# A change to a kernel

A Trainium2 kernel in Tile for eight cores. Each change is traced through the code before it is run; then its result is given, and at the end why.

## The inputs

From the reference program:

~~~python
D_MODEL = 1024
BATCH = 1
SEQ = 256
DEPTH = 2
HEAD_DIM = 64
Q_BLOCK = 128
GLA_HEADS = 4
GLA_DK = 64
GLA_DV = 128
GLA_GATE_RANK = 16
GLA_GATE_TAU = 16.0
GLA_CHUNK = 64
DSA_HEADS = 8
IDX_HEADS = 8
IDX_DIM = 64
DSA_TOPK_MAX = 256
FOX_HEADS = 8
FORGET_BIAS_MEAN = 2.0
DIL_HEADS = 8
DIL_PATTERNS = ((128, 1), (512, 4), (2048, 16))
REL_BUCKETS = 32
REL_MAX_DIST = 2048
REL_HEADS = 8
D_FF = 2816
N_EXPERTS = 8
TOP_K = 2
D_FF_EXPERT = 3584
ALPHA = (2 * DEPTH) ** 0.25
BETA = (8 * DEPTH) ** -0.25
LN_EPS = 1e-5
AB_SPLITS = (GLA_HEADS * GLA_DK, GLA_HEADS * GLA_DK, GLA_HEADS * GLA_DV, GLA_HEADS * GLA_DV, GLA_GATE_RANK,
             DSA_HEADS * HEAD_DIM, DSA_HEADS * HEAD_DIM, DSA_HEADS * HEAD_DIM,
             IDX_HEADS * IDX_DIM, IDX_DIM, IDX_HEADS)
CD_SPLITS = (FOX_HEADS * HEAD_DIM, FOX_HEADS * HEAD_DIM, FOX_HEADS * HEAD_DIM, FOX_HEADS,
             DIL_HEADS * HEAD_DIM, DIL_HEADS * HEAD_DIM, DIL_HEADS * HEAD_DIM)
W_AB = sum(AB_SPLITS)
def setup_float32(seed: int = 0) -> dict:
    key = jax.random.key(0)
    ks = iter(jax.random.split(key, 32))
    n_e = (DEPTH + 1) // 2
    n_o = DEPTH // 2
    def nrm(shape, scale):
        return jax.random.normal(next(ks), shape, jnp.float32) * scale
    return {
        "x": nrm((BATCH, SEQ, D_MODEL), 1.0),
        "ln_g": 1.0 + nrm((DEPTH, 2, D_MODEL), 0.02),
        "ln_b": nrm((DEPTH, 2, D_MODEL), 0.02),
        "rel_table": nrm((REL_BUCKETS, REL_HEADS), 0.2),
        "w_in_ab": nrm((n_e, D_MODEL, W_AB), D_MODEL ** -0.5),
        "w_gate_a": nrm((n_e, GLA_GATE_RANK, GLA_HEADS * GLA_DK), GLA_GATE_RANK ** -0.5),
        "b_gate_a": nrm((n_e, GLA_HEADS * GLA_DK), 0.1),
        "g_norm_a": 1.0 + nrm((n_e, GLA_DV), 0.02),
        "w_out_ab": nrm((n_e, MIX_AB, D_MODEL), MIX_AB ** -0.5 * BETA),
        "w_in_cd": nrm((n_o, D_MODEL, W_CD), D_MODEL ** -0.5),
        "b_forget": FORGET_BIAS_MEAN + nrm((n_o, FOX_HEADS), 0.1),
        "w_out_cd": nrm((n_o, MIX_CD, D_MODEL), MIX_CD ** -0.5 * BETA),
        "w1_dense": nrm((n_e, D_MODEL, D_FF), D_MODEL ** -0.5),
        "w3_dense": nrm((n_e, D_MODEL, D_FF), D_MODEL ** -0.5),
        "w2_dense": nrm((n_e, D_FF, D_MODEL), D_FF ** -0.5 * BETA),
        "w_router": nrm((n_o, D_MODEL, N_EXPERTS), D_MODEL ** -0.5),
        "w1_moe": nrm((n_o, N_EXPERTS, D_MODEL, D_FF_EXPERT), D_MODEL ** -0.5),
        "w3_moe": nrm((n_o, N_EXPERTS, D_MODEL, D_FF_EXPERT), D_MODEL ** -0.5),
        "w2_moe": nrm((n_o, N_EXPERTS, D_FF_EXPERT, D_MODEL), D_FF_EXPERT ** -0.5 * BETA),
    }
def setup_float32(seed=0):
    import zlib
    import numpy as np
    out = dict(_drawn_inputs(seed))
    spreads = {}
    factors = {'rel_table': 3.055,
     'w_gate_a': 2.686,
     'b_gate_a': 4.65,
     'g_norm_a': 22.365,
     'b_forget': 37.4}
    for name, (base, spread) in spreads.items():
        noise = np.random.default_rng([zlib.crc32(name.encode()), seed]).standard_normal(out[name].shape)
        drawn = base * np.exp(spread * noise) if base else spread * noise
        out[name] = jnp.asarray(drawn.astype(out[name].dtype))
    for name, factor in factors.items():
        out[name] = (out[name] * factor).astype(out[name].dtype)
    return out
def setup_inputs():
    return {k: jnp.asarray(v).astype(jnp.bfloat16) for k, v in setup_float32(0).items()}
~~~

## The kernel

This version passes the check below. Parts that the changes do not touch are left out, as marked.

~~~python
import itertools
import math
import numpy as np
import ml_dtypes
import concourse.bass as bass
from concourse import mybir
DBG = False
AX8 = ("core_a", "core_b", "hbm")
G8 = [list(range(8))]
BF = mybir.dt.bfloat16
F32 = mybir.dt.float32
ACT = mybir.ActivationFunctionType
OP = mybir.AluOpType
AX = mybir.AxisListType
ALPHA = 4.0 ** 0.25
EPS = 1e-5
NEG = -30000.0
ARS = "abs_reciprocal_sqrt_and_small"
def input_shard_spec():
    return {
        "rel_table": (None, AX8),
        "w_gate_a": (None, None, ("core_a", "core_b")),
# ... lines 23 to 32 left out
def rel_bucket(d):
    if d < 16:
        return d
    return min(31, 16 + int(np.float32(np.log(np.float32(d) / np.float32(16))) / np.float32(math.log(128.0)) * np.float32(16)))
def toeplitz_const():
    e = np.zeros((33, 384), np.float32)
    for j in range(384):
        d = 255 - j
        if d < 0:
            e[32, j] = NEG
        else:
            e[rel_bucket(d), j] = 1.0
    return e.astype(ml_dtypes.bfloat16)
def multiplicity_const():
    d = 128 + np.arange(128)[:, None] - np.arange(256)[None, :]
    mult = (d <= 128).astype(np.float32) + (d % 4 == 0) + (d % 16 == 0)
    v = np.where(d < 0, 0.0, np.where(mult == 0, NEG, np.log(np.maximum(mult, 1)))).astype(np.float32)
    hi = v.astype(ml_dtypes.bfloat16)
    lo = (v - hi.astype(np.float32)).astype(ml_dtypes.bfloat16)
    return np.stack([hi, lo], 1)
def kernel(tc, ins, outs):
    nc = tc.nc
    out = outs[0]
    V, S, T, GP = nc.vector, nc.scalar, nc.tensor, nc.gpsimd
    bf16 = ml_dtypes.bfloat16
    ET = mybir.EngineType
# ... lines 59 to 79 left out
    with tc.sbuf_pool(name="sb", bufs=1) as sp, tc.psum_pool(name="ps", bufs=1) as pp:
        def sb(name, shape, dt, off):
            return sp.tile(list(shape), dt, name=name, offset=off)
        def ps(name, bank, shape, dt=F32):
            return pp.tile(list(shape), dt, name=name, offset=bank * 2048)
        class Arena:
            def __init__(self, lo, hi):
                self.o, self.hi = lo, hi
            def __call__(self, name, shape, dt):
                n = 1
                for s in shape[1:]:
                    n *= s
                n *= 4 if dt == F32 else 2
                n = (n + 31) // 32 * 32
                o = self.o
                self.o += n
                assert self.o <= self.hi, (name, self.o, self.hi)
                return sb(name, shape, dt, o)
        def dump(name, t):
            if DBG:
                d = nc.dram_tensor("dbg_" + name, list(t.shape), t.dtype)
                nc.sync.dma_start(out=d[tuple(slice(None) for _ in t.shape)], in_=t)
        gate = [None]
        last = [None]
        def ld(t, src):
            i = nc.sync.dma_start(out=t, in_=src)
            if gate[0] is not None:
                tc.add_manual_dep(i.ins, gate[0].ins.name, mybir.DependencyInfo(mybir.DependencyClass.Sync, mybir.DependencyReason.DATA), reason="load behind send")
                gate[0] = None
            return i
        def kp(ap):
            return ap.rearrange("(k p) c -> p k c", p=128)
        with tc.manual_schedule(engines={ET.SP, ET.Activation, ET.PE, ET.DVE, ET.Pool}):
            BLK = 57344
            CR = 172032
# ... lines 115 to 134 left out
            for q in range(4):
                V.memset(wz[:, q * 128:q * 128 + 128], 0.0)
            V.memset(ones10, 2.0 ** -10)
            V.memset(ones7, 2.0 ** -7)
            for o, src, st, cm, base, cmp, fill in ((ident, ones_b, 1, -1, 0, OP.is_equal, 0.0), (tri_s, ones_b, 1, -1, 0, OP.is_ge, 0.0), (tris, ones_b, 1, -1, 0, OP.is_gt, 0.0),
                                                    (flip, ones_b, 1, 1, -127, OP.is_equal, 0.0), (foxm, wz[:, 0:128], -1, 1, 0, OP.is_ge, NEG)):
                GP.affine_select(out=o, in_=src, pattern=[[st, 128]], channel_multiplier=cm, base=base, compare_op=cmp, fill=fill)
            GP.iota(out=iota, pattern=[[1, 256]], base=1, channel_multiplier=0, allow_small_or_imprecise_dtypes=True)
            combr = ar("combr", [128, 2, 8], BF)
            pickr = ar("pickr", [128, 2, 8], BF)
            recv0 = ar.o
# ... lines 146 to 149 left out
            x2g = ar("x2g", [128, 2, 8, 128], BF)
            recv1 = ar.o
            wA = Arena(0, BLK)
            w1d = wA("w1d", [128, 8, 352], BF)
            w3d = wA("w3d", [128, 8, 352], BF)
            w2d = wA("w2d", [128, 3, 1024], BF)
            wo = wA("wo_ab", [128, 1024], BF)
            xs = wA("xs", [128, 2, 1024], BF)
            wqi = wA("wqi", [128, 8, 584], BF)
            wqk = wA("wqk", [128, 8, 256], BF)
            wv = wA("wv", [128, 8, 192], BF)
            wr = wA("wr", [128, 8, 80], BF)
            wo2 = wA("wo_cd", [128, 1024], BF)
            wcd = wA("wcd", [128, 8, 385], BF)
            wrow = wA("wrow", [8, 1024], BF)
            brow3 = wA("brow3", [1, 1024], BF)
            B1 = Arena(BLK + 4 * 16384, BLK + 7 * 16384 - 2048)
            Bt = Arena(BLK + 7 * 16384 - 2048, BLK + 7 * 16384)
            xoT = Bt("xoT", [128, 8, 32], BF)
            M1 = Bt("M1", [128, 256], BF)
            Lm = Bt("Lm", [128, 2, 256], BF)
            def wcols(off, n):
                return kp(wab[:, bass.ds(off, n)])
            ld(xs[:, 0], ins["x"][0, 0:128, :])
            ld(xs[:, 1], ins["x"][0, 128:256, :])
            rel = B1("rel", [33, 1], BF)
            V.memset(rel[:], 1.0)
            toe = B1("toe", [33, 384], BF)
            ld(toe[:], toe_d[:, :])
            ld(rel[0:32, :], ins["rel_table"][:, :])
            ld(wqi[:, :, 512:584], kp(wab[:, 3600:3672]))
            wg = B1("wg", [80, 64], BF)
            smallb = B1("smallb", [128, 4], BF)
            def wqi_part(q):
                ld(wqi[:, q * 2:q * 2 + 2, 0:512], kp(wab[q * 256:q * 256 + 256, 3088:3600]))
# ... lines 185 to 189 left out
            delta_s = cf[:]
            GP.dma_start(out=cf[:], in_=cf_d[:, :])
            GP.dma_start(out=wg[64:80, :], in_=ins["w_gate_a"][0])
            GP.dma_start(out=smallb[64:128, 0:1], in_=ins["b_gate_a"][0].rearrange("(p o) -> p o", o=1))
            GP.dma_start(out=smallb[0:64, 1:2], in_=ins["g_norm_a"][0].rearrange("(p o) -> p o", o=1))
            caus_s = B1("caus", [32, 256], F32)
            lnrow = B1("lnrow", [64, 128], BF)
# ... lines 197 to 206 left out
            def blk_part(i, which, q):
                ws, nm, o = (w1b, "w1", 0) if which == 1 else (w3b, "w3", 8192)
                if ws[i] is None:
                    ws[i] = sb(f"{nm}b{i}", [128, 8, 512], BF, BLK + i * 16384 + o)
                src = kp(ins[f"{nm}_moe"][0, 0][:, i * 512:(i + 1) * 512])
                k0, k1 = q
                ld(ws[i][:, k0:k1], src[:, k0:k1])
            def w2_part(i, f0, f1):
                if w2c[i] is None:
                    w2c[i] = sb(f"w2c{i}", [128, 28, 256], BF, i * 14336)
                src = kp(ins["w2_moe"][0, 0][:, i * 256:(i + 1) * 256])
                ld(w2c[i][:, f0:f1], src[:, f0:f1])
            w1s, w3s = kp(ins["w1_dense"][0]), kp(ins["w3_dense"][0])
            stream = []
            for t, src in ((w1d, w1s), (w3d, w3s)):
                for h in range(2):
                    stream.append((1.1, lambda t=t, src=src, h=h: ld(t[:, h * 4:h * 4 + 4], src[:, h * 4:h * 4 + 4])))
            for f in range(3):
                stream.append((0.8, lambda f=f: ld(w2d[0:(128, 128, 96)[f], f, :], ins["w2_dense"][0, f * 128:f * 128 + (128, 128, 96)[f], :])))
            for i, o in enumerate((0, 1544, 512, 2056, 1024, 2568)):
                if i == 2:
                    stream.append((0.05, lambda: ld(lnrow[0:32, :], ins["ln_g"].rearrange("l i (m p) -> (l i m) p", p=128))))
                if i == 3:
                    stream.append((0.05, lambda: ld(lnrow[32:64, :], ins["ln_b"].rearrange("l i (m p) -> (l i m) p", p=128))))
                    stream.append((0.4, lambda: ld(Lm[:].rearrange("p a b -> p (a b)"), mul_d[:, :])))
                stream.append((0.73, lambda i=i, o=o: ld(wcd[:, :, i * 64:(i + 1) * 64], kp(wcdi[:, bass.ds(pid * 64 + o, 64)]))))
            stream.append((0.45, lambda: ld(wcd[:, :, 384:385], kp(wcdi[:, bass.ds(pid + 1536, 1)]))))
            stream.append((0.4, lambda: ld(wo2[0:64], ins["w_out_cd"][0, bass.ds(pid * 64, 64), :])))
            stream.append((0.4, lambda: ld(wo2[64:128], ins["w_out_cd"][0, bass.ds(pid * 64 + 512, 64), :])))
            for i in range(7):
                for w in (1, 3):
                    for q, kk in enumerate(((0, 1), (1, 3), (3, 5), (5, 7), (7, 8))):
                        stream.append((0.4 * (kk[1] - kk[0]), lambda i=i, w=w, kk=kk: blk_part(i, w, kk)))
                        if (i, w, q) == (0, 1, 1):
                            stream.append((0.1, lambda: ld(wrow[:], ins["w_router"][0].rearrange("(k p) e -> k (p e)", p=128))))
                        if (i, w, q) == (1, 3, 1):
                            stream.append((0.05, lambda: ld(brow3[:], ins["ln_b"][1, 0:1, :])))
                        if (i, w, q) == (0, 1, 2):
                            stream.append((0.06, lambda: ld(bfg[:], bass.AP(tensor=ins["b_forget"], offset=0, ap=[[0, 128], [1, 1]]))))
                        if (i, w, q) == (1, 1, 1):
                            stream.append((0.06, lambda: ld(oneh[:], oneh_d[bass.ds(pid * 128, 128), :])))
            for i in range(4):
                for f0, f1 in ((0, 7), (7, 14), (14, 21), (21, 28)) if i < 3 else ((0, 7), (7, 14), (14, 21), (21, 25), (25, 28)):
                    stream.append((1.39, lambda i=i, f0=f0, f1=f1: w2_part(i, f0, f1)))
            stream.reverse()
            def win(us):
                while stream and us > 0:
                    d, f = stream.pop()
                    us -= d
                    f()
            V.memset(bias[:, 0:1], EPS)
            V.memset(bias[:, 1:2], 1.0)
            eps_b, one_b = bias[:, 0:1], bias[:, 1:2]
            def layernorm(pool, tag, halves, resid, li, own, own_b, stat_bank, split=False, pre=None, post=None, spaced=False):
                if pre:
                    S.preload_act_table_set(pre)
                z = pool(tag + "z", [128, 8, 32], F32)
                zz = pool(tag + "zz", [128, 2, 8, 32], BF)
                st = ps(tag + "st", stat_bank, [128, 2, 32])
                done = [0, 0]
                def stats(m1):
                    for m in range(done[1], m1):
                        T.matmul(out=st[:], lhsT=ones10, rhs=zz[:, :, m, :], start=(m == 0), stop=(m == 7))
                    done[1] = m1
                lag = []
                for c, y in enumerate(halves):
                    hs = slice(*PCS[c])
                    V.scalar_tensor_tensor(out=z[:, hs], in0=resid[:, hs], scalar=ALPHA, in1=y, op0=OP.mult, op1=OP.add)
                    S.activation(out=zz[:, 1, hs], in_=z[:, hs], func=ACT.Square)
                    lag.append(hs)
                    while len(lag) > (0 if spaced or c == 2 else 1):
                        h = lag.pop(0)
                        V.tensor_copy(out=zz[:, 0, h], in_=z[:, h])
                    if spaced and c:
                        stats(PCS[c - 1][1])
                if spaced:
                    warm(2, 5)
                stats(8)
                sm = pool(tag + "sm", [128, 3, 32], F32)
                V.tensor_copy(out=sm[:, 0], in_=st[:, 0])
                def bc(a):
                    return a.unsqueeze(1).to_broadcast([128, 8, 32])
                mean = sm[:, 0].unsqueeze(1).to_broadcast([128, 4, 32])
                V.tensor_tensor(out=z[:, 0:4], in0=z[:, 0:4], in1=st[:, 0].unsqueeze(1).to_broadcast([128, 4, 32]), op=OP.subtract)
                V.tensor_tensor(out=sm[:, 1], in0=sm[:, 0], in1=sm[:, 0], op=OP.mult)
                V.tensor_tensor(out=z[:, 4:8], in0=z[:, 4:8], in1=mean, op=OP.subtract)
                V.scalar_tensor_tensor(out=sm[:, 1], in0=st[:, 1], scalar=EPS, in1=sm[:, 1], op0=OP.add, op1=OP.subtract)
                S.activation(out=sm[:, 2], in_=sm[:, 1], func=ACT.Abs_reciprocal_sqrt)
                if post:
                    S.preload_act_table_set(post)
                H = (slice(0, 4), slice(4, 8))
                rstd = sm[:, 2].unsqueeze(1).to_broadcast([128, 4, 32])
                for h in H:
                    V.tensor_tensor(out=z[:, h], in0=z[:, h], in1=lngb[:, li * 8 + h.start:li * 8 + h.stop].unsqueeze(2).to_broadcast([128, 4, 32]), op=OP.mult)
                if split and own is not None:
                    zf = pool(tag + "zf", [128, 8, 32], F32)
                    for h in H:
                        V.tensor_tensor(out=zf[:, h], in0=z[:, h], in1=rstd, op=OP.mult)
                for h in H:
                    last[0] = V.tensor_tensor(out=own_b[:, h], in0=z[:, h], in1=rstd, op=OP.mult)
                if split and own is not None:
                    z = zf
                elif own is not None:
                    V.tensor_tensor(out=z[:], in0=z[:], in1=bc(sm[:, 2]), op=OP.mult)
                lb = lngb[:, 32 + li * 8:40 + li * 8].unsqueeze(2).to_broadcast([128, 8, 32])
                def add_shift():
                    V.tensor_tensor(out=own, in0=z[:], in1=lb, op=OP.add)
                return z, add_shift
            PCS = ((0, 4), (4, 6), (6, 8))
            nwarm = [0]
            def warm(n, bank):
                nwarm[0] += 1
                w = ps(f"warm{nwarm[0]}", bank, [128, 512])
                for i in range(n):
                    T.matmul(out=w[:], lhsT=wz[:, 0:128], rhs=wz[:], start=True, stop=True)
            def att_bias(tag, sbank, terms):
                sps = ps(tag + "S", sbank, [128, 384])
                for n, (l, r1, r0) in enumerate(terms):
                    T.matmul(out=sps[:, 384 - r1.shape[1]:384], lhsT=l, rhs=r1, start=(n == 0), stop=False)
                    T.matmul(out=sps[:, 0:128], lhsT=l, rhs=r0, start=False, stop=False)
                return sps
            def att_s(sps, q, k, stop=True):
                T.matmul(out=sps[:, 128:384], lhsT=q[:, 128:256], rhs=k, start=False, stop=False)
                T.matmul(out=sps[:, 0:128], lhsT=q[:, 0:128], rhs=k[:, 0:128], start=False, stop=stop)
            def att_max(pool, tag, sps, add1, add0):
                lg = pool(tag + "lg", [128, 384], F32)
                st = pool(tag + "st", [128, 8], F32)
                pb = pool(tag + "pb", [128, 384], BF)
                for j, a, b, ad in ((1, 128, 384, add1), (0, 0, 128, add0)):
                    V.tensor_tensor_reduce(out=lg[:, a:b], in0=sps[:, a:b], in1=ad, scale=-1.0, scalar=3e38, op0=OP.add, op1=OP.min, accum_out=st[:, j:j + 1])
                    S.activation(out=pb[:, a:b], in_=lg[:, a:b], func=ACT.Exp, bias=st[:, j:j + 1], scale=-1.0, accum_out=st[:, 2 + j:3 + j])
                return st, pb
            def att_norm(st, pb):
                for j, a, b in ((1, 128, 384), (0, 0, 128)):
                    V.reciprocal(out=st[:, 4 + j:5 + j], in_=st[:, 2 + j:3 + j])
                    V.tensor_scalar(out=pb[:, a:b], in0=pb[:, a:b], scalar1=st[:, 4 + j:5 + j], scalar2=None, op0=OP.mult)
                return pb
            def att_t(pool, tag, pb, tbank):
                pt = ps(tag + "PT", tbank, [128, 3, 128], BF)
                for i in (1, 2, 0):
                    T.transpose(out=pt[:, i], in_=pb[:, i * 128:(i + 1) * 128], identity=ident)
                return pt, pool(tag + "ptb", [128, 3, 128], BF)
            def att_o(ptb, v, o_ps):
                T.matmul(out=o_ps[:, 128:256], lhsT=v[0], rhs=ptb[:, 1], start=True, stop=False)
                T.matmul(out=o_ps[:, 128:256], lhsT=v[1], rhs=ptb[:, 2], start=False, stop=True)
                T.matmul(out=o_ps[:, 0:128], lhsT=v[0], rhs=ptb[:, 0], start=True, stop=True)
            def sjp(ap):
                return ap.rearrange("f (j S p) -> f S j p", j=2, S=8)
            def slot(ysend, m):
                c = [c for c in range(3) if PCS[c][0] <= m < PCS[c][1]][0]
                a, b = PCS[c]
                return c, ysend[:, a * 256:b * 256].rearrange("p (S m t) -> p S m t", S=8, m=b - a), m - a
            def evac(ysend, yps, m):
                dst = slot(ysend, m)[1][:, :, m - PCS[slot(ysend, m)[0]][0], :]
                src = yps.rearrange("p (S t) -> p S t", S=8)
                if m % 2:
                    last[0] = V.tensor_copy(out=dst, in_=src)
                else:
                    S.activation(out=dst, in_=src, func=ACT.Copy)
            def outproj(cc, sems, tag, w, oT, ysend, banks, dst):
                for m in range(8):
                    yps = ps(f"{tag}{m}", banks[m], [128, 256])[:]
                    T.matmul(out=yps, lhsT=w[:, m * 128:(m + 1) * 128], rhs=sjp(oT[:]), start=True, stop=True)
                    evac(ysend, yps, m)
                    if m in (3, 5, 7):
                        a2a(cc, sems, m // 2 - 1, dst, ysend)
            def piece(t, c):
                a, b = PCS[c]
                return t[:, a * 256:b * 256]
            def pview(t, c):
                return piece(t, c).rearrange("p (R f) -> p R f", R=8)
            def ysum(cc, sems, tag, yr, banks):
                for c in range(3):
                    cc.wait_inc(cc.sems[sems[c]], 16, acquire=[piece(yr, c)])
                    n = PCS[c][1] - PCS[c][0]
                    y = ps(f"{tag}{c}", banks[c], [128, n, 32])
                    for R in range(8):
                        T.matmul(out=y[:].rearrange("p m t -> p (m t)"), lhsT=ident, rhs=pview(yr, c)[:, R], start=(R == 0), stop=(R == 7))
                    yield y[:]
            def a2a(cc, sems, c, dst, src):
                cc.remote_dma_broadcast_einops(pview(dst, c), pview(src, c), remote_sem=cc.sems[sems[c]], rearrange="R p S f -> S p R f")
                gate[0] = last[0]
            def ag(cc, sems, dst, src):
                for h in range(2):
                    cc.remote_dma_broadcast_einops(dst[:, h], src[:, h * 4:h * 4 + 4].rearrange("p m t -> p (m t)"), remote_sem=cc.sems[sems[h]], repeat="R p f -> S p R f")
                gate[0] = last[0]
            def agrows(cc, i, dst, src):
                cc.remote_dma_broadcast_einops(dst[:], src[:], remote_sem=cc.sems[i], repeat="R (j p) f -> S (R p) j f", sizes={"j": 2})
                gate[0] = last[0]
            def rows(cc, i, tag, dst, row, banks, brow, hooks={}):
                ots = [ps(f"{tag}{q}", banks[q], [32, 256]) for q in range(4)]
                for q in range(4):
                    T.matmul(out=ots[q][:], lhsT=ones_b[0:1, 0:32], rhs=brow[0:1, q * 256:(q + 1) * 256], start=True, stop=False)
                yield
                for q in range(4):
                    for m in range(2):
                        T.matmul(out=ots[q][:, m * 128:(m + 1) * 128], lhsT=xob[:, q * 2 + m], rhs=ident, start=False, stop=(m == 1))
                n = len(dst) if isinstance(dst, list) else 2
                w = 1024 // n
                for q in range(4):
                    o, f = row[:, q * 256:(q + 1) * 256], ots[q][:]
                    if q % 2 == 0:
                        S.activation(out=o, in_=f, func=ACT.Copy)
                    else:
                        last[0] = V.tensor_copy(out=o, in_=f)
                    if q in hooks:
                        hooks[q]()
                    h, r = divmod((q + 1) * 256, w)
                    if r == 0:
                        agrows(cc, i + h - 1, dst[h - 1][:] if isinstance(dst, list) else dst[:, :, h * w - w:h * w], row[:, h * w - w:h * w])
                yield
            def token_norm(pool, tag, ysums, resid, diag, grow, brow, rbanks, sbank, wbank, col, raw=None):
                z = pool(tag + "z", [128, 8, 32], F32)
                zz = pool(tag + "zz", [128, 2, 8, 32], BF)
                st = ps(tag + "st", sbank, [1, 2, 32])
                ots = [ps(f"{tag}o{q}", rbanks[q], [32, 256]) for q in range(4)]
                def accum(c):
                    ms = range(*PCS[c])
                    for m in ms:
                        T.matmul(out=st[:], lhsT=ones10[:, 0:1], rhs=zz[:, :, m, :], start=(m == 0), stop=(m == 7))
                    for m in ms:
                        for i in range(2):
                            T.matmul(out=col[:, i:i + 1], lhsT=zz[:, i, m, :], rhs=ones10[:, 0:1], start=(raw is None and m == 0 and i == 0), stop=(m == 7 and i == 1))
                    for m in ms:
                        if raw is not None:
                            raw(z, m)
                    for m in ms:
                        T.matmul(out=ots[m // 2][:, m % 2 * 128:m % 2 * 128 + 128], lhsT=zz[:, 0, m, :], rhs=diag[:, m], start=(m % 2 == 0), stop=False)
                for c, y in enumerate(ysums):
                    hs = slice(*PCS[c])
                    V.scalar_tensor_tensor(out=z[:, hs], in0=resid[:, hs], scalar=ALPHA, in1=y, op0=OP.mult, op1=OP.add)
                    S.activation(out=zz[:, 1, hs], in_=z[:, hs], func=ACT.Square)
                    V.tensor_copy(out=zz[:, 0, hs], in_=z[:, hs])
                    if c:
                        accum(c - 1)
                yield z, zz
                accum(2)
                warm(1, wbank)
                rw = pool(tag + "rw", [1, 4, 32], F32)
                cl = pool(tag + "cl", [32, 8], F32)
                rwb = pool(tag + "rwb", [1, 2, 32], BF)
                S.activation(out=rw[:, 1], in_=st[:, 0], func=ACT.Square)
                S.activation(out=cl[:, 2:3], in_=col[:, 0:1], func=ACT.Square)
                V.tensor_tensor(out=rw[:, 1], in0=st[:, 1], in1=rw[:, 1], op=OP.min)
                V.tensor_scalar(out=rwb[:, 0], in0=st[:, 0], scalar1=-1.0, scalar2=None, op0=OP.mult)
                V.scalar_tensor_tensor(out=rw[:, 2], in0=st[:, 1], scalar=EPS, in1=rw[:, 1], op0=OP.add, op1=OP.subtract)
                V.tensor_tensor(out=cl[:, 2:3], in0=col[:, 1:2], in1=cl[:, 2:3], op=OP.min)
                V.scalar_tensor_tensor(out=cl[:, 3:4], in0=col[:, 1:2], scalar=EPS, in1=cl[:, 2:3], op0=OP.add, op1=OP.subtract)
                S.activation(out=rwb[:, 1], in_=rw[:, 2], func=ACT.Sqrt)
                S.activation(out=cl[:, 5:6], in_=cl[:, 3:4], func=ACT.Sqrt)
                V.reciprocal(out=cl[:, 4:5], in_=cl[:, 5:6])
                for i, w in enumerate((grow, brow)):
                    for q in range(4):
                        T.matmul(out=ots[q][:], lhsT=rwb[:, i], rhs=w[0:1, q * 256:(q + 1) * 256], start=False, stop=(i == 1))
                yield rw, cl, ots
            def token_rows(cc, i, dst, row, ots, rstd, hooks={}):
                n = len(dst) if isinstance(dst, list) else 2
                w = 1024 // n
                for q in range(4):
                    o = row[:, q * 256:(q + 1) * 256]
                    if q % 2 == 0:
                        S.activation(out=o, in_=ots[q][:], func=ACT.Copy, scale=rstd)
                    else:
                        last[0] = V.tensor_scalar(out=o, in0=ots[q][:], scalar1=rstd, scalar2=None, op0=OP.mult)
                    if q in hooks:
                        hooks[q]()
                    h, r = divmod((q + 1) * 256, w)
                    if r == 0:
                        agrows(cc, i + h - 1, dst[h - 1][:] if isinstance(dst, list) else dst[:, :, h * w - w:h * w], row[:, h * w - w:h * w])
            def diag_of(t, li):
                GP.tensor_tensor(out=t[:], in0=ident.unsqueeze(1).to_broadcast([128, 8, 128]), in1=lngb[:, li * 8:li * 8 + 8].unsqueeze(2).to_broadcast([128, 8, 128]), op=OP.mult)
            with tc.collective(replica_groups=G8, shared_outs=[maskr[:], o1r[:], x1g[:], y1r[:], x2g[:]], sems=11) as cc:
                warm(6, 7)
                xT = B1("xT", [128, 8, 256], BF)
                xTv = xT[:].rearrange("q k (j t) -> q k j t", j=2)
# ... lines 482 to 499 left out
                scr = nc.dram_tensor("toescr", [1, 384], BF)
# ... lines 501 to 542 left out
                def topk(a, b):
                    for r in range(a, b):
                        V.max(out=top8[:, r], in_=work[:])
                        V.match_replace(out=work[:], in_to_replace=top8[:, r], in_values=work[:], imm_value=-3e38)
# ... lines 547 to 619 left out
                def KX(i):
                    return Kx[H2, i].rearrange("p a b -> p (a b)")
# ... lines 622 to 625 left out
                def at_mm(o, l, q0):
                    T.matmul(out=o, lhsT=l, rhs=qt[H2, q0:q0 + 64], start=True, stop=True)
# ... lines 628 to 645 left out
                S.activation(out=sq[:], in_=gops[:], func=ACT.Square)
                cc.wait_inc(cc.sems[0], 16, acquire=[maskr[:]])
                T.matmul(out=dS[:, 128:384], lhsT=ident, rhs=maskr[:, 1], start=False, stop=False)
                T.matmul(out=dS[:, 0:128], lhsT=ident, rhs=maskr[:, 0, 0:128], start=False, stop=True)
# ... lines 650 to 697 left out
                def ffn_h(f):
                    n = 128 if f < 2 else 96
                    hps = [ps(f"hps{f}{i}", ((4, 5), (6, 3), (4, 5))[f][i], [128, 256]) for i in range(2)]
                    for h in range(2):
                        if f == 0:
                            cc.wait_inc(cc.sems[(3, 9)[h]], 16, acquire=[x1g[:, h]])
                        for i, w in enumerate((w1d, w3d)):
                            for k in range(h * 4, h * 4 + 4):
# ... lines 706 to 709 left out
                def ffn_y(f):
                    n = 128 if f < 2 else 96
                    for m in range(8):
                        T.matmul(out=yb[m // 2][:, m % 2], lhsT=w2d[0:n, f, m * 128:(m + 1) * 128], rhs=hT[0:n, f], start=(f == 0 and m % 2 == 0), stop=(f == 2 and m % 2 == 1))
# ... lines 714 to 755 left out
                for h in range(2):
                    cc.wait_inc(cc.sems[(6, 10)[h]], 16, acquire=[x2g[:, h]])
                    for i in range(2):
                        for k in range(h * 4, h * 4 + 4):
# ... lines 760 to 788 left out
            v2 = cA("v2", [128, 2, 128], BF)
            S.activation(out=v2[:], in_=vtr[:], func=ACT.Copy)
            odps = ps("odps", 7, [128, 256])
            ofps = ps("ofps", 5, [128, 256])
            warm(2, 6)
            dPT, dptb = att_t(cA, "dil", dP, 3)
            S.activation(out=dptb[:], in_=dPT[:], func=ACT.Copy)
            att_norm(fSt, fP)
            warm(1, 6)
            fPT, fptb = att_t(cA, "fox", fP, 2)
            V.tensor_copy(out=fptb[:], in_=fPT[:])
            att_o(dptb, [v2[:, j, 64:128] for j in range(2)], odps[64:128])
            o2T = cA("o2T", [128, 256], BF)
            S.activation(out=o2T[64:128], in_=odps[64:128], func=ACT.Copy)
            att_o(fptb, [v2[:, j, 0:64] for j in range(2)], ofps[0:64])
            S.activation(out=o2T[0:64], in_=ofps[0:64], func=ACT.Copy)
            warm(1, 6)
            o2send = Arena(recv1, 212800)("o2send", [128, 2048], BF)
            rA = Arena(recv0, recv1)
            outq = [rA(f"outq{h}", [128, 2, 256], BF) for h in range(4)]
            o2r = rA("o2r", [128, 2048], BF)
            x3r = rA("x3r", [128, 2, 1024], BF)
            y2r = rA("y2r", [128, 2048], BF)
            Xg = sb("Xg", [128, 8, 256], BF, recv0 + 4096)
            GT = rA("GT", [128, 2, 256], BF)
            with tc.collective(replica_groups=G8, shared_outs=[t[:] for t in outq] + [o2r[:], x3r[:], combr[:], pickr[:], y2r[:]], sems=14) as cc:
                outproj(cc, (0, 1, 4), "op2", wo2, o2T, o2send, (4, 0, 1, 2, 3, 7, 6, 5), o2r)
                lps = ps("lps", 0, [32, 8])
                for k in range(8):
                    T.matmul(out=lps[:], lhsT=lngb[:, 48 + k:49 + k].to_broadcast([128, 32]), rhs=wrt[:, k], start=(k == 0), stop=False)
                warm(3, 2)
                win(5.2)
                mA = Arena(recv1, 212800)
                hM = mA("hM", [128, 28, 256], BF)
                sil = mA("sil", [128, 2, 2, 256], BF)
                hA = Arena(recv1 + 4096, recv1 + 14336)
                GP.memset(sil[:], 0.0)
                x3o = x1o
                orow = hA("orow3", [32, 1024], BF)
                rt = hA("rt", [32, 32], F32)
                comb = hA("comb", [32, 8], BF)
                lsb = hA("lsb", [32, 8], F32)
                pick = hA("pick", [32, 8], BF)
                hooks = {}
                send_rows = rows(cc, 5, "otp3", x3r, orow, (7, 3, 1, 2), brow3, hooks)
                next(send_rows)
                z3, shift = layernorm(hA, "l3", ysum(cc, (0, 1, 4), "os2", o2r, (4, 6, 4)), x2o[:], 2, x3o[:], xob[:], 5, True, ARS, "silu_and_others")
                warm(4, 4)
                for k in range(8):
                    T.matmul(out=lps[:], lhsT=z3[:, k], rhs=wrt[:, k], start=False, stop=(k == 7))
                V.max(out=rt[:, 0:8], in_=lps[:])
                V.tensor_copy(out=lsb[:], in_=lps[:])
                last[0] = V.tensor_scalar(out=pick[:], in0=lsb[:], scalar1=rt[:, 1:2], scalar2=None, op0=OP.is_ge)
                agrows(cc, 2, pickr, pick)
                win(0.3)
                V.tensor_scalar(out=rt[:, 8:9], in0=rt[:, 0:1], scalar1=rt[:, 1:2], scalar2=-0.5, op0=OP.add, op1=OP.mult)
                def gates():
                    S.activation(out=rt[:, 16:24], in_=lsb[:], func=ACT.Tanh, bias=rt[:, 8:9])
                    V.tensor_scalar(out=rt[:, 24:32], in0=lsb[:], scalar1=rt[:, 1:2], scalar2=0.5, op0=OP.is_ge, op1=OP.mult)
                def send_gates():
                    V.scalar_tensor_tensor(out=comb[:], in0=rt[:, 16:24], scalar=1.0, in1=rt[:, 24:32], op0=OP.add, op1=OP.mult)
                hooks[0] = gates
                hooks[2] = send_gates
                next(send_rows)
                agrows(cc, 3, combr, comb)
                shift()
                dump("x3o", x3o[:])
                dump("comb", comb[:])
                warm(7, 4)
                win(1000.0)
                cc.wait_inc(cc.sems[2], 16, acquire=[pickr[:]])
                gt = hA("gt", [128, 2, 8], F32)
                gsel = sb("gsel", [128, 2], F32, recv1 + 16384)
                mkb = hA("mkb", [128, 2], BF)
                for j in range(2):
                    V.scalar_tensor_tensor(out=gt[:, j], in0=pickr[:, j], scalar=1.0, in1=oneh[:], op0=OP.mult, op1=OP.mult, accum_out=mkb[:, j:j + 1])
                pps = ps("pps", 5, [128, 4])
                T.matmul(out=pps[:, 2:3], lhsT=ones_b, rhs=mkb[:, 0:1], start=True, stop=False)
                T.matmul(out=pps[:, 2:3], lhsT=ones_b, rhs=mkb[:, 1:2], start=False, stop=True)
                T.matmul(out=pps[:, 0:1], lhsT=tris, rhs=mkb[:, 0:1], start=True, stop=True)
                T.matmul(out=pps[:, 1:2], lhsT=ones_b, rhs=mkb[:, 0:1], start=True, stop=False)
                T.matmul(out=pps[:, 1:2], lhsT=tris, rhs=mkb[:, 1:2], start=False, stop=True)
                warm(2, 4)
                cnt = sb("cnt", [1, 1], mybir.dt.int32, recv1 + 16384 + 32)
                V.tensor_scalar(out=cnt[:], in0=pps[0:1, 2:3], scalar1=1.0, scalar2=None, op0=OP.max)
                pos = hA("pos", [128, 2], F32)
                V.scalar_tensor_tensor(out=pos[:], in0=pps[:, 0:2], scalar=1.0, in1=mkb[:], op0=OP.add, op1=OP.mult)
                P = [sb(f"P{j}", [128, 256], BF, x2off + j * 512) for j in range(2)]
                for j in range(2):
# ... lines 878 to 891 left out
                for h in range(2):
                    cc.wait_inc(cc.sems[5 + h], 16, acquire=[x3r[:, :, h * 512:h * 512 + 512]])
                    for j in range(2):
                        for k in range(h * 4, h * 4 + 4):
                            T.matmul(out=xps[k // 2][:, k % 2].shape_from_register(rPE), lhsT=x3r[:, j, k * 128:(k + 1) * 128], rhs=P[j][:].shape_from_register(rPE), start=(j == 0 and k % 2 == 0), stop=(j == 1 and k % 2 == 1))
                for k2 in range(4):
                    o_, i_ = Xg[:, k2 * 2:k2 * 2 + 2], xps[k2][:]
                    if k2 % 2:
                        V.tensor_copy(out=o_.shape_from_register(shp["DVE"][1]), in_=i_.shape_from_register(shp["DVE"][1]))
                    else:
                        S.activation(out=o_.shape_from_register(shp["ACT"][1]), in_=i_.shape_from_register(shp["ACT"][1]), func=ACT.Copy)
                rW = T.shape_register(8)
                def filler(k):
                    nwarm[0] += 1
                    w = ps(f"warm{nwarm[0]}", 6, [128, 512])
                    for i in range(k):
                        T.matmul(out=w[:].shape_from_register(rW), lhsT=wz[:, 0:128], rhs=wz[:].shape_from_register(rW), start=True, stop=True)
                rT2, rS2, rD2 = T.shape_register(6), T.shape_register(7), V.shape_register(6)
                cc.wait_inc(cc.sems[3], 16, acquire=[combr[:]])
                for j in range(2):
                    V.scalar_tensor_tensor(out=gt[:, j], in0=combr[:, j], scalar=1.0, in1=oneh[:], op0=OP.mult, op1=OP.mult, accum_out=gsel[:, j:j + 1])
                for j in range(2):
                    V.tensor_scalar(out=P[j][:], in0=P[j][:], scalar1=gsel[:, j:j + 1], scalar2=None, op0=OP.mult)
                def back_maps():
                    gtp = ps("gtp", 3, [128, 2, 256], BF)
                    for j in range(2):
                        for st in range(2):
                            T.transpose(out=gtp[:, st, j * 128:(j + 1) * 128], in_=P[j][:, st * 128:(st + 1) * 128], identity=ident)
                    for st in range(2):
                        V.tensor_copy(out=GT[:, st].rearrange("s (S j p) -> s S j p", S=8, j=2), in_=sjp(gtp[:, st]))
                    two = (nreg["PE"] + 127) // 256
                    T.move_shape([rW], [[(1, ((328 - nreg["PE"]) // 256) * 511 + 1)]])
                    T.move_shape([rT2], [[(1, two * 127 + 1)]])
                    T.move_shape([rS2], [[(1, two * 255 + 1)]])
                    V.move_shape([rD2], [[(1, ((nreg["DVE"] + 127) // 256) * 127 + 129)]])
                for f in range(28):
                    hps = ps(f"mh{f}", 4 + f % 4, [128, 2, 256])
                    b, fo = f // 4, (f % 4) * 128
                    for i, w in enumerate((w1b[b], w3b[b])):
                        for k in range(8):
                            T.matmul(out=hps[:, i].shape_from_register(rPE), lhsT=w[:, k, fo:fo + 128], rhs=Xg[:, k].shape_from_register(rPE), start=(k == 0), stop=(k == 7))
# ... lines 933 to 936 left out
                    if f == 2:
                        back_maps()
                S.preload_act_table_set("sqrt_and_others")
                eA = Arena(BLK, BLK + 20480)
                y2s = eA("y2s", [128, 2048], BF)
                yT = eA("yT", [128, 3, 256], BF)
                GP.memset(yT[:], 0.0)
                ysd = eA("ysd", [128, 2, 2, 128], BF)
                GP.memset(ysd[:], 0.0)
                dg4 = eA("dg4", [128, 8, 128], BF)
                diag_of(dg4, 3)
                def down_y(m, fs, yps):
                    for f in fs:
                        T.matmul(out=yps[:].shape_from_register(rPE), lhsT=w2c[m // 2][:, f, (m % 2) * 128:(m % 2) * 128 + 128], rhs=hM[:, f].shape_from_register(rPE), start=(f == 0), stop=(f == 27))
                    if fs[-1] == 27:
                        S.activation(out=yT[:, m % 2 + m // 7].shape_from_register(shp["ACT"][0]), in_=yps[:].shape_from_register(shp["ACT"][0]), func=ACT.Copy)
                def down_t(m):
                    tps = ps(f"mt{m}", 2 + m % 2, [128, 2, 128], BF)
                    T.transpose(out=tps[:, 0], in_=yT[:, m % 2 + m // 7, 0:128], identity=ident)
                    T.matmul(out=tps[:, 1].shape_from_register(rT2), lhsT=yT[:, m % 2 + m // 7, 128:256], rhs=ident.shape_from_register(rT2), is_transpose=True)
                    V.tensor_copy(out=ysd[:, m % 2].rearrange("p a b -> p (a b)").shape_from_register(rD2), in_=tps[:].rearrange("p a b -> p (a b)").shape_from_register(rD2))
# ... lines 958 to 1005 left out
                for h in range(4):
                    hs = slice(h * 256, h * 256 + 256)
                    cc.wait_inc(cc.sems[9 + h], 16, acquire=[outq[h][:]])
                    nc.sync.dma_start(out=ov[:, :, hs], in_=outq[h][:])
~~~

## The check

Each version is built for the chip and then run in the instruction-level simulator with its race detector on. The run must end, and the outputs must be finite and agree with the reference within bounds. A version can fail by a data race, a semaphore race, a deadlock, NaN or inf, wrong values, a read of memory that it has not written, or a refusal by the build. The simulator fills memory that was never written with NaN and refuses most reads of bytes that still belong to an earlier tile. Tile gives a tile its slot at its first write; tiles of one tag take their slots in the order in which the code first writes them, while other ready work may be reordered; a deadlock over slots is found when the kernel is built.

## Change 1, to the kernel above

~~~diff
--- before.py
+++ after.py
@@ -163,6 +163,7 @@
             wcd = wA("wcd", [128, 8, 385], BF)
             wrow = wA("wrow", [8, 1024], BF)
             brow3 = wA("brow3", [1, 1024], BF)
+            grow3 = wA("grow3", [1, 1024], BF)
             B1 = Arena(BLK + 4 * 16384, BLK + 7 * 16384 - 2048)
             Bt = Arena(BLK + 7 * 16384 - 2048, BLK + 7 * 16384)
             xoT = Bt("xoT", [128, 8, 32], BF)
@@ -241,6 +242,8 @@
                             stream.append((0.1, lambda: ld(wrow[:], ins["w_router"][0].rearrange("(k p) e -> k (p e)", p=128))))
                         if (i, w, q) == (1, 3, 1):
                             stream.append((0.05, lambda: ld(brow3[:], ins["ln_b"][1, 0:1, :])))
+                        if (i, w, q) == (1, 3, 2):
+                            stream.append((0.05, lambda: ld(grow3[:], ins["ln_g"][1, 0:1, :])))
                         if (i, w, q) == (0, 1, 2):
                             stream.append((0.06, lambda: ld(bfg[:], bass.AP(tensor=ins["b_forget"], offset=0, ap=[[0, 128], [1, 1]]))))
                         if (i, w, q) == (1, 1, 1):
@@ -415,21 +418,30 @@
                     if r == 0:
                         agrows(cc, i + h - 1, dst[h - 1][:] if isinstance(dst, list) else dst[:, :, h * w - w:h * w], row[:, h * w - w:h * w])
                 yield
-            def token_norm(pool, tag, ysums, resid, diag, grow, brow, rbanks, sbank, wbank, col, raw=None):
+            def token_norm(pool, tag, ysums, resid, diag, grow, brow, rbanks, sbank, wbank, col, raw=None, mid=None):
                 z = pool(tag + "z", [128, 8, 32], F32)
                 zz = pool(tag + "zz", [128, 2, 8, 32], BF)
-                st = ps(tag + "st", sbank, [1, 2, 32])
+                joint = col is None
+                if joint:
+                    stc = ps(tag + "st", sbank, [32, 66])
+                    st, col = stc[0:1, 0:64].rearrange("p (a t) -> p a t", a=2), stc[:, 64:66]
+                else:
+                    st = ps(tag + "st", sbank, [1, 2, 32])[:]
                 ots = [ps(f"{tag}o{q}", rbanks[q], [32, 256]) for q in range(4)]
                 def accum(c):
                     ms = range(*PCS[c])
                     for m in ms:
-                        T.matmul(out=st[:], lhsT=ones10[:, 0:1], rhs=zz[:, :, m, :], start=(m == 0), stop=(m == 7))
-                    for m in ms:
-                        for i in range(2):
-                            T.matmul(out=col[:, i:i + 1], lhsT=zz[:, i, m, :], rhs=ones10[:, 0:1], start=(raw is None and m == 0 and i == 0), stop=(m == 7 and i == 1))
-                    for m in ms:
                         if raw is not None:
                             raw(z, m)
+                    def row_sums():
+                        for m in ms:
+                            T.matmul(out=st, lhsT=ones10[:, 0:1], rhs=zz[:, :, m, :], start=(m == 0 and not joint), stop=(m == 7 and not joint))
+                    def col_sums():
+                        for m in ms:
+                            for i in range(2):
+                                T.matmul(out=col[:, i:i + 1], lhsT=zz[:, i, m, :], rhs=ones10[:, 0:1], start=(m == 0 and i == 0), stop=(m == 7 and i == 1))
+                    for g in (col_sums, row_sums) if joint and c == 0 else (row_sums, col_sums):
+                        g()
                     for m in ms:
                         T.matmul(out=ots[m // 2][:, m % 2 * 128:m % 2 * 128 + 128], lhsT=zz[:, 0, m, :], rhs=diag[:, m], start=(m % 2 == 0), stop=False)
                 for c, y in enumerate(ysums):
@@ -448,12 +460,16 @@
                 S.activation(out=rw[:, 1], in_=st[:, 0], func=ACT.Square)
                 S.activation(out=cl[:, 2:3], in_=col[:, 0:1], func=ACT.Square)
                 V.tensor_tensor(out=rw[:, 1], in0=st[:, 1], in1=rw[:, 1], op=OP.min)
-                V.tensor_scalar(out=rwb[:, 0], in0=st[:, 0], scalar1=-1.0, scalar2=None, op0=OP.mult)
+                V.tensor_scalar(out=rwb[:, 0] if mid is None else rw[:, 0], in0=st[:, 0], scalar1=-1.0, scalar2=None, op0=OP.mult)
                 V.scalar_tensor_tensor(out=rw[:, 2], in0=st[:, 1], scalar=EPS, in1=rw[:, 1], op0=OP.add, op1=OP.subtract)
                 V.tensor_tensor(out=cl[:, 2:3], in0=col[:, 1:2], in1=cl[:, 2:3], op=OP.min)
                 V.scalar_tensor_tensor(out=cl[:, 3:4], in0=col[:, 1:2], scalar=EPS, in1=cl[:, 2:3], op0=OP.add, op1=OP.subtract)
-                S.activation(out=rwb[:, 1], in_=rw[:, 2], func=ACT.Sqrt)
+                S.activation(out=rwb[:, 1] if mid is None else rw[:, 3], in_=rw[:, 2], func=ACT.Sqrt)
                 S.activation(out=cl[:, 5:6], in_=cl[:, 3:4], func=ACT.Sqrt)
+                if mid is not None:
+                    V.tensor_copy(out=rwb[:, 0], in_=rw[:, 0])
+                    S.activation(out=rwb[:, 1], in_=rw[:, 3], func=ACT.Copy)
+                    mid(rw)
                 V.reciprocal(out=cl[:, 4:5], in_=cl[:, 5:6])
                 for i, w in enumerate((grow, brow)):
                     for q in range(4):
@@ -814,8 +830,10 @@
             with tc.collective(replica_groups=G8, shared_outs=[t[:] for t in outq] + [o2r[:], x3r[:], combr[:], pickr[:], y2r[:]], sems=14) as cc:
                 outproj(cc, (0, 1, 4), "op2", wo2, o2T, o2send, (4, 0, 1, 2, 3, 7, 6, 5), o2r)
                 lps = ps("lps", 0, [32, 8])
-                for k in range(8):
-                    T.matmul(out=lps[:], lhsT=lngb[:, 48 + k:49 + k].to_broadcast([128, 32]), rhs=wrt[:, k], start=(k == 0), stop=False)
+                gbps = ps("gbps", 2, [1, 16])
+                for i in range(2):
+                    for k in range(8):
+                        T.matmul(out=gbps[:, i * 8:i * 8 + 8], lhsT=lngb[:, (16, 48)[i] + k:(17, 49)[i] + k], rhs=wrt[:, k], start=(k == 0), stop=(k == 7))
                 warm(3, 2)
                 win(5.2)
                 mA = Arena(recv1, 212800)
@@ -829,35 +847,48 @@
                 comb = hA("comb", [32, 8], BF)
                 lsb = hA("lsb", [32, 8], F32)
                 pick = hA("pick", [32, 8], BF)
-                hooks = {}
-                send_rows = rows(cc, 5, "otp3", x3r, orow, (7, 3, 1, 2), brow3, hooks)
-                next(send_rows)
-                z3, shift = layernorm(hA, "l3", ysum(cc, (0, 1, 4), "os2", o2r, (4, 6, 4)), x2o[:], 2, x3o[:], xob[:], 5, True, ARS, "silu_and_others")
-                warm(4, 4)
-                for k in range(8):
-                    T.matmul(out=lps[:], lhsT=z3[:, k], rhs=wrt[:, k], start=False, stop=(k == 7))
-                V.max(out=rt[:, 0:8], in_=lps[:])
-                V.tensor_copy(out=lsb[:], in_=lps[:])
+                dg3 = hA("dg3", [128, 8, 128], BF)
+                diag_of(dg3, 2)
+                onef = hA("onef", [1, 128], F32)
+                GP.memset(onef[:], 1.0)
+                wrtg = hA("wrtg", [128, 8, 8], F32)
+                gb = hA("gb", [1, 16], F32)
+                V.tensor_copy(out=gb[:], in_=gbps[:])
+                V.tensor_tensor(out=wrtg[:], in0=wrt[:], in1=lngb[:, 16:24].unsqueeze(2).to_broadcast([128, 8, 8]), op=OP.mult)
+                S.preload_act_table_set("sqrt_and_others")
+                def raw_logits(z, m):
+                    T.matmul(out=lps[:, 0:8], lhsT=z[:, m], rhs=wrtg[:, m], start=(m == 0), stop=False)
+                def end_logits(rw):
+                    T.matmul(out=lps[:, 0:8], lhsT=rw[:, 0], rhs=gb[:, 0:8], start=False, stop=False)
+                    T.matmul(out=lps[:, 0:8], lhsT=rw[:, 3], rhs=gb[:, 8:16], start=False, stop=True)
+                tn = token_norm(hA, "l3", ysum(cc, (0, 1, 4), "os2", o2r, (4, 6, 4)), x2o[:], dg3, grow3, brow3, (7, 3, 1, 2), 5, 6, None, raw_logits, end_logits)
+                z3, _ = next(tn)
+                rw3, cl3, ots3 = next(tn)
+                V.max(out=rt[:, 0:8], in_=lps[:, 0:8])
+                V.tensor_copy(out=lsb[:], in_=lps[:, 0:8])
                 last[0] = V.tensor_scalar(out=pick[:], in0=lsb[:], scalar1=rt[:, 1:2], scalar2=None, op0=OP.is_ge)
                 agrows(cc, 2, pickr, pick)
                 win(0.3)
+                token_rows(cc, 5, x3r, orow, ots3, cl3[:, 4:5])
+                S.preload_act_table_set("silu_and_others")
                 V.tensor_scalar(out=rt[:, 8:9], in0=rt[:, 0:1], scalar1=rt[:, 1:2], scalar2=-0.5, op0=OP.add, op1=OP.mult)
-                def gates():
-                    S.activation(out=rt[:, 16:24], in_=lsb[:], func=ACT.Tanh, bias=rt[:, 8:9])
-                    V.tensor_scalar(out=rt[:, 24:32], in0=lsb[:], scalar1=rt[:, 1:2], scalar2=0.5, op0=OP.is_ge, op1=OP.mult)
-                def send_gates():
-                    V.scalar_tensor_tensor(out=comb[:], in0=rt[:, 16:24], scalar=1.0, in1=rt[:, 24:32], op0=OP.add, op1=OP.mult)
-                hooks[0] = gates
-                hooks[2] = send_gates
-                next(send_rows)
+                V.tensor_scalar(out=rt[:, 9:10], in0=rt[:, 8:9], scalar1=cl3[:, 4:5], scalar2=None, op0=OP.mult)
+                S.activation(out=rt[:, 16:24], in_=lsb[:], func=ACT.Tanh, bias=rt[:, 9:10], scale=cl3[:, 4:5])
+                V.tensor_scalar(out=rt[:, 24:32], in0=lsb[:], scalar1=rt[:, 1:2], scalar2=0.5, op0=OP.is_ge, op1=OP.mult)
+                V.reciprocal(out=rw3[:, 2], in_=rw3[:, 3])
+                bps = ps("bps", 6, [128, 2, 32])
+                for i, q in enumerate((0, 2)):
+                    T.matmul(out=bps[:, i], lhsT=onef[:], rhs=rw3[:, q], start=True, stop=True)
+                for i, op in enumerate((OP.add, OP.mult)):
+                    V.tensor_tensor(out=z3[:], in0=z3[:], in1=bps[:, i].unsqueeze(1).to_broadcast([128, 8, 32]), op=op)
+                V.scalar_tensor_tensor(out=comb[:], in0=rt[:, 16:24], scalar=1.0, in1=rt[:, 24:32], op0=OP.add, op1=OP.mult)
                 agrows(cc, 3, combr, comb)
-                shift()
-                dump("x3o", x3o[:])
-                dump("comb", comb[:])
+                for o, a, li, op in ((z3, z3, 16, OP.mult), (x3o, z3, 48, OP.add)):
+                    V.tensor_tensor(out=o[:], in0=a[:], in1=lngb[:, li:li + 8].unsqueeze(2).to_broadcast([128, 8, 32]), op=op)
                 warm(7, 4)
                 win(1000.0)
                 cc.wait_inc(cc.sems[2], 16, acquire=[pickr[:]])
-                gt = hA("gt", [128, 2, 8], F32)
+                gt = sb("gt", [128, 2, 8], F32, recv1 + 16384 + 64)
                 gsel = sb("gsel", [128, 2], F32, recv1 + 16384)
                 mkb = hA("mkb", [128, 2], BF)
                 for j in range(2):
@@ -907,12 +938,12 @@
                     for i in range(k):
                         T.matmul(out=w[:].shape_from_register(rW), lhsT=wz[:, 0:128], rhs=wz[:].shape_from_register(rW), start=True, stop=True)
                 rT2, rS2, rD2 = T.shape_register(6), T.shape_register(7), V.shape_register(6)
-                cc.wait_inc(cc.sems[3], 16, acquire=[combr[:]])
-                for j in range(2):
-                    V.scalar_tensor_tensor(out=gt[:, j], in0=combr[:, j], scalar=1.0, in1=oneh[:], op0=OP.mult, op1=OP.mult, accum_out=gsel[:, j:j + 1])
-                for j in range(2):
-                    V.tensor_scalar(out=P[j][:], in0=P[j][:], scalar1=gsel[:, j:j + 1], scalar2=None, op0=OP.mult)
                 def back_maps():
+                    cc.wait_inc(cc.sems[3], 16, acquire=[combr[:]])
+                    for j in range(2):
+                        V.scalar_tensor_tensor(out=gt[:, j], in0=combr[:, j], scalar=1.0, in1=oneh[:], op0=OP.mult, op1=OP.mult, accum_out=gsel[:, j:j + 1])
+                    for j in range(2):
+                        V.tensor_scalar(out=P[j][:], in0=P[j][:], scalar1=gsel[:, j:j + 1], scalar2=None, op0=OP.mult)
                     gtp = ps("gtp", 3, [128, 2, 256], BF)
                     for j in range(2):
                         for st in range(2):
~~~

### Trace

1. Hunks in the diff's order.
   - `grow3 [1,1024]` joins arena `wA` (2048 bytes).
   - A stream load of `ln_g[1,0]` is appended at `(1,3,2)`.
   - `token_norm` gains `mid` and a joint mode: one tile `[32,66]`, st in columns 0-63, col in 64-65. The `raw` call moves ahead of the sums, and the start flags change.
   - `rw[:,0]`/`rw[:,3]` take fp32 copies when `mid` is set.
   - `gbps [1,16]` in bank 2 replaces the beta matmuls into `lps`.
   - layernorm and `rows` for l3 become `token_norm` and `token_rows`. The hunk itself takes `dg3`, `onef`, `wrtg`, `gb` from `hA`; `bps` is in bank 6.
   - `gt` moves to recv1+16448.
   - The wait on sems[3] and the P scaling move into `back_maps`.

2. Space in `wA`, from the printed allocations: 5632+5632+6144+2048+4096+9344+4096+3072+1280+2048+6176+2048+2048 = 53664. With `grow3` the total is 55712, against 57344. Any `wA` tile in the left-out lines is not seen. `hA` offers 10240 bytes. Orow 2048, rt 128, three 32s, dg3 2048, onef 512, wrtg 256, gb 64, z 1024, zz 1024, rw 512, cl 32, rwb 128, mkb 32 and pos 32 make 7936. Both fit.

3. Is `grow3` written before the ots matmuls read it? `win` pops in order. `brow3` comes at (1,3,1), then one 0.8 piece, then `grow3`. The old code read `brow3` right after `win(5.2)`, so that load was already popped there. Whether the next two items were popped too depends on `win` calls in left-out lines. The new read is at the end of `token_norm`, still before `win(0.3)`. About 24 us of stream precedes the load and the printed 5.2 is only the last window, so a miss would need the budget to stop within one item of `brow3`. It stays a small open risk.

4. Joint statistics in bank 5. At c=0 `col_sums` goes first: m=0,i=0 has start=True and clears the bits of the bank on quadrant 0. Then i=1 meets a clear bit at column 65 and overwrites. m=1..3 add. `row_sums` follows with start=False: columns 0-63 are clear, so m=0 overwrites and m=1..3 add. At c=1 (m=4,5) and c=2 (m=6,7) no start is set, so both groups add. The columns are disjoint, which is what the Trainium skill's PSUM page asks of two groups in one bank and quadrant. Row matmuls never get stop=True in joint mode; that page measured `last_mm` as without effect on hardware, and the last column matmul (m=7, i=1) in the bank does have stop=True. The values hold.

5. Other calls of `token_norm`: with col passed and raw None, start is `(m == 0 and i == 0)` as before. A call with raw in left-out lines would see a changed start; none is printed.

6. `gbps` in bank 2. Eight matmuls fill columns 0-7, and eight with a new start fill 8-15. The second start clears bits, not data, so the first eight values survive. But next comes `warm(3, 2)`, a `[128,512]` tile in the same bank, while `V.tensor_copy(out=gb[:], in_=gbps[:])` is written later. Does warm destroy the sums? Warm takes its slot at its first write, and a tile's release depends on all its accessors, the copy among them. So PE stops at warm until VectorE has copied. Does that copy need PE work after warm? VectorE's preceding instructions are the odd evacuations of `op2`, fed by PE matmuls before warm. Between them stand only loads and Pool work, and `gb` lies over older tiles whose readers precede warm. No cycle forms if each engine keeps its own order, and warm merely comes late. It would turn into a deadlock only if allocation followed the written order across engines, which nothing printed states.

7. Logits. raw: `lhsT=z[:, m]` [128,32], `rhs=wrtg[:, m]` [128,8], start at m=0, alone in bank 0. `end_logits` adds -mean·(g·w) with `rw[:, 0]`, and std·(b·w) with `rw[:, 3]`; `gb` columns 0-7 come from `lngb` 16-23 and 8-15 from 48-55. So lps = std × logits. Is the top-2 choice still right? std is positive, so `is_ge` gives the same choice. Tanh takes scale rstd and bias rt[:,8]·rstd, which restores the old argument. `rw[:, 0]` and `rw[:, 3]` are written before `mid(rw)`.

8. Rows. ots = zz·diag(g) − mean·g + std·b, times `cl[:, 4:5]` in `token_rows`. Banks 7,3,1,2 each take two starts-by-column: m even clears, m odd overwrites a clear half. Sends use sems 5 and 6 over halves of 512, as the later waits `cc.sems[5 + h]` expect. Order 2, 5, 6, 3 is kept.

9. x3o. `bps`: onef [1,128] against rw3[:,0] and rw3[:,2], the latter being the reciprocal of std, written just before. z3 gets +(−mean), ×rstd, ×g, then +b into x3o. Each VectorE instruction has one PSUM input. `warm(1, 6)` lies before `bps`, and `os21` in bank 6 was read at c=1. `xob` is no longer written for l3; its only printed l3 reader was `rows`, which is gone.

10. Moved wait. Now `gt` is touched at f==2, after hM's first write. Would hM wait on a `gt` in `hA` that is written later? `gt` was moved to recv1+16384+64, past `sil` (ends at recv1+16384), `gsel` (8 bytes) and `cnt` (at +32), so that cycle cannot arise. The P scaling now comes after the `xps` matmuls on PE, which want unscaled P, and before the transposes into `gtp`. `combr` is read only behind its wait with acquire. The remaining `hA` tiles have their last readers before hM: `pos` and `mkb` in building P, comb in its send.

11. Tables: `sqrt_and_others` is loaded before Square and Sqrt, `silu_and_others` before Tanh, after the Copy rows. The reference functions match what layernorm computed.

12. Weighing. No certain fault was found. Riskiest is `gbps` read behind `warm(3, 2)` in one bank, closed by the release that waits for `V.tensor_copy(out=gb[:], in_=gbps[:])`. Next is `grow3` being popped in time. The forecast is a pass, with a slot deadlock or a read of unwritten memory as the lesser possibilities.

Verdict before the run: it passes the check (chance of passing: 70 in 100).

### Result

The version passed the check.

## Why change 1 passed

A near version deadlocked:

~~~text
concourse.bass_interp.DeadlockException: Deadlock detected!
Tile yT_2125 (needed by I-2126, InstMemset from kernel.py::967) is waiting for a slot of tag 'offset=61440 bytes=1536 bufs=1 align_bytes=32' of pool 'sb' (bufs=1); live tiles on the bytes of that tag's free slots: w1b0_188.
Tile hM_1207 (needed by I-1522, InstTensorTensor from kernel.py::960) is waiting for a slot of tag 'offset=196192 bytes=14336 bufs=1 align_bytes=32' of pool 'sb' (bufs=1); live tiles on the bytes of that tag's free slots: gt_1405, l3z_1224.
[cut]
~~~

From that version to this one (the hunks that bear on the fault; 4 others are left out):

~~~diff
--- before.py
+++ after.py
@@ -875,11 +884,10 @@
                 V.scalar_tensor_tensor(out=comb[:], in0=rt[:, 16:24], scalar=1.0, in1=rt[:, 24:32], op0=OP.add, op1=OP.mult)
                 agrows(cc, 3, combr, comb)
-                def own_rows():
-                    for o, a, li, op in ((z3, z3, 16, OP.mult), (x3o, z3, 48, OP.add)):
-                        V.tensor_tensor(out=o[:], in0=a[:], in1=lngb[:, li:li + 8].unsqueeze(2).to_broadcast([128, 8, 32]), op=op)
+                for o, a, li, op in ((z3, z3, 16, OP.mult), (x3o, z3, 48, OP.add)):
+                    V.tensor_tensor(out=o[:], in0=a[:], in1=lngb[:, li:li + 8].unsqueeze(2).to_broadcast([128, 8, 32]), op=op)
                 warm(7, 4)
                 win(1000.0)
                 cc.wait_inc(cc.sems[2], 16, acquire=[pickr[:]])
-                gt = hA("gt", [128, 2, 8], F32)
+                gt = sb("gt", [128, 2, 8], F32, recv1 + 16384 + 64)
                 gsel = sb("gsel", [128, 2], F32, recv1 + 16384)
                 mkb = hA("mkb", [128, 2], BF)
@@ -932,5 +940,4 @@
                 rT2, rS2, rD2 = T.shape_register(6), T.shape_register(7), V.shape_register(6)
                 def back_maps():
-                    own_rows()
                     cc.wait_inc(cc.sems[3], 16, acquire=[combr[:]])
                     for j in range(2):
~~~

The place where the near version broke is the space that `hM` takes over. `hM` sits at recv1 and its message tag gives 14336 bytes, covering the whole range of `hA`, which ends at recv1 + 14336. Every `hA` tile first written before `hM` must therefore have its last access, read or write, written before the first write of `hM`, if that access is a VectorE instruction, as that write is, or needs work behind that write.

The change moves the wait on `cc.sems[3]` and the gate products into `back_maps`, called at `f == 2`, after `hM` is first written. Those products write `gt`. The line that keeps this right is `gt = sb("gt", [128, 2, 8], F32, recv1 + 16384 + 64)`, outside `hM`. Likewise the loop whose last entry is `(x3o, z3, 48, OP.add)` runs before the expert loop, so `z3`, the `l3z` tile, is finished.

The near version had `gt = hA("gt", [128, 2, 8], F32)` and called `own_rows()` inside `back_maps`. Its message names exactly these: `hM_1207` waits for the slot held by `gt_1405, l3z_1224`. Their releases lie behind VectorE instructions written after the first `hM` write, which is itself on VectorE, and `manual_schedule` keeps that engine in written order, so the wait closes on itself. `yT_2125` waiting for `w1b0_188` likely follows from it, since the expert matmuls stall.

That a tile gets its slot at its first write is stated under the check; that the slot stays taken while accesses to the tile are still to come is read from the message's live tiles.

On a chip. No chip run of this version is shown, and a pass in the simulator leaves that open.

The trace in hindsight. The forecast was right. Step 10 decided it: it asked whether `hM` would wait on `gt` and closed that with the moved offset. It did not name `z3`, the message's other holder; that is covered only by "The remaining `hA` tiles have their last readers before hM", with `pos`, `mkb` and comb as examples.

Recounted: `wA` 53664 and 55712 and `hA` 7936 stand. Step 12 ranked `gbps` behind `warm(3, 2)` as riskiest; the run settles that, and the popping of `grow3`, for this schedule. Steps 2, 3 and 5 leaned on left-out lines and said so. Step 6 rested on a guess about allocation order, marked as such.

To carry over. When work is moved later on an engine whose order is fixed, past that engine's first write of a tile that reuses an arena's bytes, list every arena tile the moved lines still touch and check that each lies outside those bytes, is finished before that write, or is first written after the last use of the tile that reuses the bytes.
